# Two stacks of recurrent token mixers, gated experts and convolutional feed-forward layers

A Trainium2 kernel in raw Bass, and a series of changes to it. Each change is traced through the code, then its result is given.

The kernel carries 256 tokens of width 1024 through two stacks of layers, keeping `x` and `h` on chip as feature-major tiles and streaming weight chunks through a ring of ten units. PE computes projections and token mixing into eight PSUM banks, ScalarE evacuates banks and evaluates table functions, and VectorE does convolution taps, products and scans. Working tensors are columns of one `arena`, handed out by `Arena.take` and reused after `join()`. Each `Engine.do` returns a semaphore and count; the tokens passed as `after` become waits, and V, S and G also wait for their own previous count before every step. `join()` makes the next step of each of PE, V, S and G wait for the last step of all four.

## The inputs

The reference program's inputs, by name, type and shape:

~~~text
x: float32 [1, 256, 1024]
c: float32 [1, 1024]
norm_mix_g: float32 [2, 1024]
norm_ffn_g: float32 [2, 1024]
final_norm_g: float32 [1024]
w_ada: float32 [2, 1024, 6144]
b_ada: float32 [2, 6144]
w_in: float32 [2, 1024, 3336]
conv_w: float32 [2, 4, 768]
conv_b: float32 [2, 768]
ssd_dt_bias: float32 [2, 8]
ssd_a_log: float32 [2, 8]
ssd_d: float32 [2, 8]
ssd_norm_g: float32 [2, 512]
hgrn_lower_bounds: float32 [2, 256]
hgrn_norm_g: float32 [2, 256]
w_out: float32 [2, 1024, 1024]
w_grp: float32 [2, 1024, 4]
b_grp: float32 [2, 4]
w_exp: float32 [2, 1024, 32]
b_exp: float32 [2, 32]
w_gate: float32 [2, 32, 1024, 256]
w_up: float32 [2, 32, 1024, 256]
w_down: float32 [2, 32, 256, 1024]
c_2: float32 [1, 1024]
ada_w_2: float32 [2, 1024, 6144]
ada_b_2: float32 [2, 6144]
norm_g_2: float32 [2, 4, 1024]
ffn_w_up_2: float32 [2, 1024, 5632]
ffn_conv_w_2: float32 [2, 3, 5632]
ffn_conv_b_2: float32 [2, 5632]
ffn_w_down_2: float32 [2, 2816, 1024]
rg_w_in_2: float32 [1, 1024, 2048]
rg_conv_w_2: float32 [1, 4, 1024]
rg_conv_b_2: float32 [1, 1024]
rg_wa_2: float32 [1, 4, 256, 256]
rg_ba_2: float32 [1, 1024]
rg_wx_2: float32 [1, 4, 256, 256]
rg_bx_2: float32 [1, 1024]
rg_lambda_2: float32 [1, 1024]
rg_w_out_2: float32 [1, 1024, 1024]
gla_w_in_2: float32 [1, 1024, 3088]
gla_w_alpha_2: float32 [1, 16, 512]
gla_b_alpha_2: float32 [1, 512]
gla_norm_g_2: float32 [1, 256]
gla_w_out_2: float32 [1, 1024, 1024]
~~~

## The kernel

This version passes the check below. Parts that the changes do not touch are left out, as marked.

~~~python
from contextlib import ExitStack
import numpy as np
import concourse.bass as bass
from concourse import mybir
F32 = mybir.dt.float32
U32 = mybir.dt.uint32
ALU = mybir.AluOpType
ACT = mybir.ActivationFunctionType
AX = mybir.AxisListType
P = 128
D = 1024
T = 256
KT = D // P
DEPTH = 2
EPS = 1e-6
SSD_HEADS, SSD_GROUPS, SSD_CONV = 8, 2, 4
HEAD = 64
HG_HEADS = RET_HEADS = 4
N_GROUPS, PER_GROUP = 4, 8
N_EXPERTS = N_GROUPS * PER_GROUP
FE = D // 4
GATE_FLOOR = 1e-30
TANH_FLOOR = 1e-19
LN_SHIFT = 2.0 ** 40
RG_BLOCKS, RG_CONV, RG_C = 4, 4, 8.0
GLA_HEADS, GLA_DK, GLA_DV, GLA_RANK, GLA_TAU = 4, 128, 256, 16, 16.0
D_FF = ((8 * D // 3 + 127) // 128) * 128
FT = D_FF // P
FFN_CONV = 3
TRI = T + P
LEVELS = [1, 2, 4, 8, 16, 32, 64]
BIG = 1e30
GROUP_SLOTS = 128
N_SLOTS = N_GROUPS * GROUP_SLOTS
COLS = {
# ... lines 36 to 52 left out
N_COLS = _at
UNIT = 2048
IN_WIDTHS = [512, 264, 512, 512, 512, 512, 512]
# ... lines 56 to 72 left out
class Engine:
    def __init__(self, sem, in_order):
        self.sem, self.in_order = sem, in_order
        self.count, self.steps, self.held = 0, [], []
    def last(self):
        return (self.sem, self.count)
    def do(self, emit, *after):
        waits = [a for a in after if a is not None] + self.held
        self.held = []
        if self.in_order:
            waits.append(self.last())
        self.count += 1
        self.steps.append(([w for w in waits if w[1] > 0], emit))
        return (self.sem, self.count)
    def pad_to(self, count):
        assert count >= self.count, (count, self.count)
        if count > self.count:
            sem, now = self.sem, self.count
            self.steps.append(([(sem, now)], ("pad", count - now)))
            self.count = count
    def play(self, eng):
        self.play_steps(eng, self.steps, [])
# ... lines 95 to 120 left out
def two_stacks_kernel(nc, weights, table, x_in, out):
    with ExitStack() as ctx:
        def sb(name, cols):
            return ctx.enter_context(nc.sbuf_tensor(name, [P, cols], F32))
        def sem(name):
            return ctx.enter_context(nc.semaphore(name))
        RING_UNITS = 10
# ... lines 128 to 139 left out
        overflow = ctx.enter_context(nc.sbuf_tensor("overflow", [P, 1], mybir.dt.int32))
        banks = [ctx.enter_context(nc.psum_tensor(f"bank{i}", [P, 512], F32)) for i in range(8)]
        s_table, s_x, s_out = sem("s_table"), sem("s_x"), sem("s_out")
        s_ring = [sem(f"s_ring{i}") for i in range(RING_UNITS)]
        ADA_BANK = 2
        PE = Engine(sem("s_tensor"), False)
        V = Engine(sem("s_vector"), True)
        S = Engine(sem("s_scalar"), True)
        G = Engine(sem("s_gpsimd"), True)
        TABLE, X_IN = (s_table, 16), (s_x, 16)
        def col(name, i=0, n=1, parts=P):
            o = OFFSET[name] + i
            return tab[0:parts, o:o + n]
        def join():
            ends = [e.last() for e in (PE, V, S, G)]
            for e in (PE, V, S, G):
                e.held = e.held + ends
        class Arena:
            def __init__(self):
                self.at = 0
            def take(self, *shape):
                n = int(np.prod(shape))
                ap = arena[:, self.at:self.at + n]
                self.at += n
                assert self.at <= 17408, self.at
                if len(shape) == 2:
                    return ap.rearrange("p (a b) -> p a b", b=shape[1])
                if len(shape) == 3:
                    return ap.rearrange("p (a b c) -> p a b c", b=shape[1], c=shape[2])
                return ap
        def tt(e, o, a, b, op, *after):
            return e.do(lambda g: g.tensor_tensor(o, a, b, op), *after)
        def ts(e, o, a, s1, s2, op0, op1, *after):
            if s2 is None:
                return e.do(lambda g: g.tensor_scalar(o, a, s1, None, op0), *after)
            return e.do(lambda g: g.tensor_scalar(o, a, s1, s2, op0, op1), *after)
        def stt(o, a, s, b, op0, op1, *after):
            return V.do(lambda g: g.scalar_tensor_tensor(out=o, in0=a, scalar=s, in1=b, op0=op0, op1=op1), *after)
        def recip(o, a, *after):
            return V.do(lambda g: g.reciprocal(o, a), *after)
        def act(o, a, func, *after, scale=1.0, bias=None):
            b = bias if bias is not None else 0.0
            if bias is None and func != ACT.Copy:
                b = col("zero", parts=a.shape[0])
                if a.shape[0] != P:
                    pass
            return S.do(lambda g: g.activation(o, a, func, bias=b, scale=scale), *after)
        def copy(e, o, a, *after):
            if e is S:
                return S.do(lambda g: g.activation(o, a, ACT.Copy, bias=0.0, scale=1.0), *after)
            return e.do(lambda g: g.tensor_copy(o, a), *after)
# ... lines 191 to 208 left out
        def consumed_step(chunk, token):
            assert consumed[chunk] in (None, token), (chunk, consumed[chunk], token)
            consumed[chunk] = token
            return token
        def weight(name, l, i):
            k = taken[0]
            if k == len(order):
                place_chunk((name, l, i))
            assert order[k] == (name, l, i), (order[k], name, l, i)
            taken[0] += 1
            start, n, _ = where[k]
            return ring[:, start:start + n], (s_ring[k % RING_UNITS], 16 * (k // RING_UNITS + 1)), k
        class Banks:
            def __init__(self, ids):
                self.ids, self.n, self.free = ids, 0, {i: None for i in ids}
            def take(self):
                i = self.ids[self.n % len(self.ids)]
                self.n += 1
                return i, banks[i], self.free[i]
        def run(steps):
            for _ in steps:
                pass
        def features(*args, **kw):
            run(feature_steps(*args, **kw))
        def tokens(*args, **kw):
            run(token_steps(*args, **kw))
        def chunk_features(name, l, i, *args, **kw):
            yield from feature_steps(*(args[0:1] + weight(name, l, i) + args[1:]), **kw)
        def chunk_tokens(name, l, i, *args, **kw):
            yield from token_steps(*(args[0:1] + weight(name, l, i) + args[1:]), **kw)
        def feature_steps(rot, w, landed, chunk, ncols, rhs, nk, evacuate, ready=None):
            wv = w.rearrange("p (k n) -> p k n", k=nk)
            tiles = -(-ncols // P)
            done = None
            for m0 in range(0, tiles, 2):
# ... lines 244 to 257 left out
                yield
        def token_steps(rot, w, landed, chunk, rhs, evacuate, ready=None):
            wv = w.rearrange("p (k n) -> p k n", k=KT)
            for b in range(2):
                i, bank, free = rot.take()
                def emit(g, b=b, bank=bank):
                    for k in range(KT):
                        ins = g.matmul(bank[:, :], rhs[:, k, b * P:(b + 1) * P], wv[:, k, :],
                                       start=(k == 0), stop=(k == KT - 1))
                    return ins
                done = PE.do(emit, landed, free, ready)
                if b == 1:
                    consumed_step(chunk, done)
                rot.free[i] = evacuate(b, bank[:, :], done)
                yield
        def causal_conv(bank, out, done, weight_of, bias_of, taps, free=None):
            for j in range(2):
                first = act(out[j], bank[:, j, :], ACT.Identity, done, free, scale=weight_of(j, taps - 1),
                            bias=bias_of(j))
            for j in range(2):
                for tap in range(taps - 2, -1, -1):
                    d = taps - 1 - tap
                    last = stt(out[j][:, d:], bank[:, j, 0:T - d], weight_of(j, tap), out[j][:, d:],
                               ALU.mult, ALU.add, first)
            return last
        def inverse_rms(src, tiles, ones, sq, bank, width, *after):
            for k in tiles:
                if k % 2:
                    q = act(sq[:, k, :], src[:, k, :], ACT.Square, *after)
                else:
                    q = tt(V, sq[:, k, :], src[:, k, :], src[:, k, :], ALU.mult, *after)
                done = PE.do(lambda g, k=k: g.matmul(bank[:, 0:T], ones, sq[:, k, :], start=(k == tiles[0]),
                                                     stop=(k == tiles[-1])), q, *after)
            act(rstd_tmp[:, :], bank[:, 0:T], ACT.Ln, done, V.last(), scale=1.0 / width, bias=col("eps"))
            return act(rstd[:, :], rstd_tmp[:, :], ACT.Exp, scale=-0.5)
        ones = col("ones", 0, P)
        ones_head = col("ones_head", 0, P)
        ident = col("ident", 0, P)
        def modulated_norm(mod, gain, shift_at, scale_at):
            join()
            a = Arena()
            sq = a.take(KT, T)
            gain1 = small[:, 0:8]
            g1 = stt(gain1, mod[:, scale_at:scale_at + 8], col("one"), gain, ALU.add, ALU.mult)
            r = inverse_rms(x, list(range(KT)), ones, sq, banks[0], D)
            for k in range(KT):
                m = stt(h[:, k, :], x[:, k, :], gain1[:, k:k + 1], rstd[:, :], ALU.mult, ALU.mult, r)
                last = act(h[:, k, :], h[:, k, :], ACT.Identity, m, bias=mod[:, shift_at + k:shift_at + k + 1])
            return last
        class Modulations:
            def __init__(self, chunks):
                self.chunks, self.bank = chunks, None
                self.begun = 0
                self.scaled = self.summed = None
                self.acc_free, self.bank_free = [None, None], None
            def step(self):
                if self.begun == len(self.chunks):
                    return
                name, l, i, c_at, bias = self.chunks[self.begun]
                self.add_bias()
                w, landed, chunk = weight(name, l, i)
                wv = w.rearrange("p (k n) -> p k n", k=KT)
                p = self.begun % 2
                acc = ada_acc[:, 512 * p:512 * p + 512]
                for k in range(KT):
                    c_k = c_act[:, c_at + k:c_at + k + 1]
                    if k == 0:
                        done = ts(V, acc, wv[:, k, :], c_k, None, ALU.mult, None, landed, self.acc_free[p])
                    else:
                        done = stt(acc, wv[:, k, :], c_k, acc, ALU.mult, ALU.add)
                consumed_step(chunk, done)
                self.sum_rows()
                self.scaled = (acc, p, 4 * self.begun, bias, done)
                self.begun += 1
# ... lines 332 to 335 left out
                    def emit(g):
                        for m in range(4):
                            ins = g.matmul(bank[:, m:m + 1], acc[:, m * P:(m + 1) * P], col("one"),
                                           start=True, stop=True)
                        return ins
# ... lines 341 to 343 left out
            def add_bias(self):
                if self.summed is not None:
                    bank, dst, bias, done = self.summed
                    self.bank_free = tt(V, mods[:, dst:dst + 4], bank[:, 0:4], bias, ALU.add, done)
                    self.summed = None
            def through(self, layer, chunks):
                while self.begun < 12 * layer + chunks:
                    self.step()
                self.settle()
            def settle(self):
                self.add_bias()
                self.sum_rows()
                self.add_bias()
            def state(self):
                return (self.begun, self.scaled, self.summed, list(self.acc_free), self.bank_free)
            def restore(self, state):
                self.begun, self.scaled, self.summed, acc_free, self.bank_free = state
                self.acc_free = list(acc_free)
        class Background:
            def __init__(self, *steps):
                self.steps = list(steps)
            def step(self, n=1):
                while n and self.steps:
                    try:
                        next(self.steps[0])
                        n -= 1
                    except StopIteration:
                        self.steps.pop(0)
            def finish(self):
                while self.steps:
                    self.step()
        def weighted_values(bank, rows, cols, v, g384, *after):
            def emit(g):
                g.matmul(bank[rows, cols:cols + T], v[0], g384[:, 0:T], start=True, stop=False)
                return g.matmul(bank[rows, cols + P:cols + T], v[1], g384[:, T:TRI], start=False, stop=True)
            return PE.do(emit, *after)
        def leveled_scores(q, k, cum, heads, nt, a, rot, beside, *after):
            scores = a.take(4, TRI)
            expo2, both2 = a.take(2, nt * T), a.take(2, nt * T)
# ... lines 383 to 426 left out
            def views(n):
                seg = dict(n=nt * T // (2 * halves[n]), t=2 * halves[n])
                flat = [v.rearrange("p n t -> p (n t)").rearrange("p (n t) -> p n t", **seg) for v in (cum, q, k)]
                return flat + [expo2[:, n % 2, :].rearrange("p (n t) -> p n t", **seg),
                               both2[:, n % 2, :].rearrange("p (n t) -> p n t", **seg)]
# ... lines 432 to 438 left out
            def factors(n, e, read):
                half = halves[n]
                _, qv, kv, ev, bv = views(n)
                tt(V, bv[:, :, 0:half], kv[:, :, 0:half], ev[:, :, 0:half], ALU.mult, e, read)
                return tt(V, bv[:, :, half:], qv[:, :, half:], ev[:, :, half:], ALU.mult)
# ... lines 444 to 446 left out
            for n in range(len(halves)):
# ... lines 448 to 451 left out
                waiting = products(both_v, both_v, halves[n] == P, w)
                mask = level_mask[:, n * P:(n + 1) * P] if halves[n] < P else None
                read[n % 2] = PE.last()
                e = e_next
                beside()
            place(waiting, mask)
            return scores, V.last()
        def head_norm_gate(src_bank, dst, gain, ones_m, width, gate, sq, o, sum_bank, tiles, *after):
            for n in tiles:
                s = copy(S, o[:, n, :], src_bank[:, n, :], *after)
            for n in tiles:
                tt(V, sq[:, n, :], o[:, n, :], o[:, n, :], ALU.mult, s)
                done = PE.do(lambda g, n=n: g.matmul(sum_bank[:, 0:T], ones_m, sq[:, n, :], start=True, stop=True),
                             V.last(), S.last())
                act(rstd_tmp[:, :], sum_bank[:, 0:T], ACT.Ln, done, V.last(), scale=1.0 / width, bias=col("eps"))
                r = act(rstd[:, :], rstd_tmp[:, :], ACT.Exp, scale=-0.5)
                stt(o[:, n, :], o[:, n, :], gain(n), rstd[:, :], ALU.mult, ALU.mult, r)
                tt(V, dst(n), o[:, n, :], gate[:, n, :], ALU.mult)
        ada = Modulations([(name, l, i, 8 * which, col(("b_ada", "b_ada_2")[which], 48 * l + 4 * i, 4))
                           for name, l, which in (("ada", 0, 0), ("ada", 1, 0), ("ada_2", 0, 1), ("ada_2", 1, 1))
                           for i in range(12)])
        ada.bank = banks[2]
        def ada_until(layer):
            if ada.begun < 12 * layer:
                ada.step()
        def token_mixer(l, mod, h_ready):
            join()
            a = Arena()
            mixed = a.take(KT, T)
            conv = a.take(6, T)
            silu_z, sig_hg, silu_rg = a.take(4, T), a.take(2, T), a.take(2, T)
            v_tok, xs_tok = a.take(2, 512), a.take(2, 512)
            hq, hk, cum_f = a.take(2, T), a.take(2, T), a.take(2, T)
            rq, rk = a.take(2, T), a.take(2, T)
            dt_u, dt_e, dt, cum = a.take(T), a.take(T), a.take(T), a.take(T)
            log_f, ones_row = a.take(2, T), a.take(T)
            V.do(lambda g: g.memset(ones_row, 1.0))
            rot, pair = Banks([0, 1]), Banks([6, 7])
            def convolve(base):
                def evacuate(m0, bank, done):
                    m = base + m0
                    f = causal_conv(bank, [conv[:, m + j, :] for j in range(2)], done,
                                    lambda j, tap: col("conv_w", (l * SSD_CONV + tap) * 6 + m + j),
                                    lambda j: col("conv_b", l * 6 + m + j), SSD_CONV)
                    act(conv[:, base + m0:base + m0 + 2, :], conv[:, base + m0:base + m0 + 2, :], ACT.Silu, f)
                    return f
                return evacuate
            neg_a = lower[0:8, 4 * DEPTH:4 * DEPTH + 1]
            conv_bc = convolve(4)
            def bc_dt(m0, bank, done):
                if m0 == 0:
                    return conv_bc(0, bank, done)
                act(neg_a, col("a_log", l, parts=8), ACT.Exp)
                u = ts(V, dt_u[0:8, :], bank[0:8, 0, :], col("dt_bias", l, parts=8), None, ALU.add, None, done)
                z = stt(dt_e[0:8, :], dt_u[0:8, :], -1.0, dt_u[0:8, :], ALU.mult, ALU.max, S.last())
                act(dt_e[0:8, :], dt_e[0:8, :], ACT.Exp, z, scale=-1.0)
                z = act(dt_e[0:8, :], dt_e[0:8, :], ACT.Ln, bias=col("one", parts=8))
                stt(dt[0:8, :], dt_u[0:8, :], 0.0, dt_e[0:8, :], ALU.max, ALU.add, z)
                ts(V, dt_e[0:8, :], dt[0:8, :], neg_a, -1.0, ALU.mult, ALU.mult)
                V.do(lambda g: g.tensor_tensor_scan(cum[0:8, :], ones_row[0:8, :], dt_e[0:8, :], 0.0,
                                                    ALU.mult, ALU.add))
                return u
            def hf_hq(m0, bank, done):
# ... lines 515 to 521 left out
                ts(V, hk[:, :, :], hk[:, :, :], -1.0, 1.0, ALU.mult, ALU.add)
                g_ = act(log_f[:, :, :], log_f[:, :, :], ACT.Ln, g_, scale=LN_SHIFT)
                ts(V, log_f[:, :, :], log_f[:, :, :], -float(np.log(LN_SHIFT)), None, ALU.add, None, g_)
                for j in range(2):
                    V.do(lambda g, j=j: g.tensor_tensor_scan(cum_f[:, j, :], ones_row, log_f[:, j, :], 0.0,
                                                             ALU.mult, ALU.add))
                return f
            run(chunk_features("in", l, 1, rot, 264, h, KT, bc_dt, h_ready))
            run(chunk_features("in", l, 0, rot, 512, h, KT, convolve(0)))
            beside = Background(
                chunk_features("in", l, 5, rot, 512, h, KT,
                               lambda m0, bank, done: copy(S, silu_z[:, m0:m0 + 2, :], bank, done)),
                chunk_features("in", l, 2, rot, 512, h, KT, hf_hq),
                chunk_tokens("in", l, 3, rot, h, lambda b, bank, done: copy(S, v_tok[:, b, :], bank, done)),
                chunk_features("in", l, 4, rot, 512, h, KT,
                               lambda m0, bank, done: copy(S, (rq, rk)[m0 // 2][:, :, :], bank, done)),
                chunk_features("in", l, 6, rot, 512, h, KT,
                               lambda m0, bank, done: copy(S, (sig_hg, silu_rg)[m0 // 2][:, :, :], bank, done)))
            mark = a.at
            score = a.take(2, TRI)
            dec, gmat = a.take(2, TRI), a.take(2, TRI)
            cols8 = a.take(4, 8)
            sq, o = a.take(4, T), a.take(4, T)
            conv_ready = [S.last(), V.last()]
            def turn_cols(g):
                for n, (src, b) in enumerate(((cum, 0), (cum, 1), (dt, 0), (dt, 1))):
                    ins = g.matmul(banks[3][:, n * 8:(n + 1) * 8], src[0:8, b * P:(b + 1) * P], ident[0:8, 0:8],
                                   start=True, stop=True)
                return ins
            turned = PE.do(turn_cols, *conv_ready)
            copy(V, cols8[:, :, :].rearrange("p a b -> p (a b)"), banks[3][:, 0:32], turned)
            beside.step()
            for grp in range(2):
                r = slice(64 * grp, 64 * grp + 64)
                i, bank, free = pair.take()
                def emit(g, r=r, bank=bank):
                    g.matmul(bank[:, 0:T], conv[r, 4, 0:P], conv[r, 5, :], start=True, stop=True)
                    return g.matmul(bank[:, T:TRI], conv[r, 4, P:T], conv[r, 5, P:T], start=True, stop=True)
# ... lines 560 to 563 left out
                def emit(g):
                    for m in range(4):
                        ins = g.transpose(bank[:, m * P:(m + 1) * P], conv[:, m, b * P:(b + 1) * P], ident)
                    return ins
# ... lines 568 to 593 left out
            for n in range(SSD_HEADS):
                grp, s2 = n // 4, n % 2
                spread_cum(n + 2)
                e_next = decay(n + 1) if n + 1 < SSD_HEADS else None
                stt(gmat[:, s2, 0:T], score[:, grp, 0:T], cols8[:, 2, n:n + 1], dec[:, s2, 0:T],
                    ALU.mult, ALU.mult, e, g_free[s2])
                d = stt(gmat[:, s2, T:TRI], score[:, grp, T:TRI], cols8[:, 3, n:n + 1], dec[:, s2, T:TRI],
                        ALU.mult, ALU.mult)
                rows = slice(64 * (n % 2), 64 * (n % 2) + 64)
                beside.step()
                g_free[s2] = weighted_values(banks[4 + n // 4], rows, (n // 2 % 2) * T,
                                             [xs_tok[:, b, n * HEAD:(n + 1) * HEAD] for b in range(2)],
                                             gmat[:, s2, :], d, xs_ready)
                if n % 2:
                    ada_until(1)
                e = e_next
            done = PE.last()
            act(silu_z[:, :, :], silu_z[:, :, :], ACT.Silu)
            for m in range(4):
                stt(o[:, m, :], conv[:, m, :], col("ssd_d", 4 * l + m),
                    banks[4 + m // 2][:, (m % 2) * T:(m % 2 + 1) * T], ALU.mult, ALU.add, done)
                out_read = tt(V, o[:, m, :], o[:, m, :], silu_z[:, m, :], ALU.mult, S.last())
            beside.step()
            for grp in range(2):
                r = inverse_rms(o, [2 * grp, 2 * grp + 1], ones, sq, banks[3], 256, V.last(), S.last())
                for m in (2 * grp, 2 * grp + 1):
                    stt(mixed[:, m, :], o[:, m, :], col("ssd_norm_g", 4 * l + m), rstd[:, :],
                        ALU.mult, ALU.mult, r)
            beside.finish()
            act(silu_rg[:, :, :], silu_rg[:, :, :], ACT.Silu)
            act(sig_hg[:, :, :], sig_hg[:, :, :], ACT.Sigmoid)
            join()
            a.at = mark
            scores, done = leveled_scores(hq, hk, cum_f, [(n // 2, 64 * (n % 2), 64) for n in range(4)], 2, a,
                                          pair, lambda: ada_until(1))
            for n in range(HG_HEADS):
                rows = slice(64 * (n % 2), 64 * (n % 2) + 64)
                last = weighted_values(banks[4], rows, (n // 2) * T,
                                       [v_tok[:, b, n * HEAD:(n + 1) * HEAD] for b in range(2)],
                                       scores[:, n, :], done, out_read)
            sq, o = a.take(2, T), a.take(2, T)
            head_norm_gate(banks[4][:, :].rearrange("p (a t) -> p a t", t=T), lambda n: mixed[:, 4 + n, :],
                           lambda n: col("hgrn_norm_g", 2 * l + n), ones_head, HEAD, sig_hg, sq, o, banks[3],
                           (0, 1), last)
            join()
            a.at = mark
            ra, rb = a.take(2, T), a.take(2, T)
            cos = col("cos", 0, T).unsqueeze(1).broadcast_to([P, 2, T])
# ... lines 642 to 671 left out
                def add(m0, bank, done, c=c):
                    for j in range(2):
                        m = 4 * c + m0 + j
                        r = stt(x[:, m, :], bank[:, j, :], mod[:, 16 + m:17 + m], x[:, m, :],
                                ALU.mult, ALU.add, done)
                    return r
                run(chunk_features("out", l, c, rot, 512, mixed, KT, add, ready))
        def moe(l, mod):
# ... lines 680 to 685 left out
            X = AX.X
# ... lines 687 to 695 left out
            def reduce(o, i, op):
                return V.do(lambda g: g.tensor_reduce(o, i, X, op))
# ... lines 698 to 760 left out
                        def turn_h(g, b=b, c=c, bank=bank):
                            for k in range(4):
                                ins = g.transpose(bank[:, k * P:(k + 1) * P],
                                                  h[:, 4 * c + k, b * P:(b + 1) * P], ident)
                            return ins
# ... lines 766 to 769 left out
                    def gather(g, k=k, bank=bank):
                        g.matmul(bank[:, :], h_tok[:, 0, k * P:(k + 1) * P], pick[:, 0, :], start=True, stop=False)
                        return g.matmul(bank[:, :], h_tok[:, 1, k * P:(k + 1) * P], pick[:, 1, :],
                                        start=False, stop=True)
# ... lines 774 to 805 left out
                        def gate_up(g, lo, hi, wv=wv, p=p, grp=grp):
                            for k in range(lo, hi):
                                ins = g.matmul(banks[4 + p][:, :], gath[:, k, grp * P:(grp + 1) * P], wv[:, k, :],
                                               start=(k == 0), stop=(k == KT - 1))
                            return ins
# ... lines 811 to 813 left out
                        def turn_hid(g, q=q):
                            for f in range(2):
                                ins = g.transpose(banks[6 + q][:, f * P:(f + 1) * P], hid[:, q, f * P:(f + 1) * P],
                                                  ident)
                            return ins
# ... lines 819 to 857 left out
            def dense_experts():
# ... lines 859 to 861 left out
                def turn(g):
                    for b in range(2):
                        ins = g.transpose(banks[1][0:32, b * P:(b + 1) * P], cmb[:, b, :], ident)
                    return ins
# ... lines 866 to 883 left out
                for e in range(N_EXPERTS + 1):
                    if e < N_EXPERTS:
# ... lines 886 to 888 left out
                        wv = w.rearrange("p (k n) -> p k n", k=KT)
                        def half(g, bank, base, wv=wv):
                            for m in range(2):
                                for k in range(KT):
# ... lines 893 to 924 left out
            PRELUDE, V_PRELUDE, V_STEPS = 24, 40, 16
# ... lines 926 to 928 left out
            def beside_expert(e):
                V.pad_to(v_start + V_PRELUDE + V_STEPS * e)
                if ada.begun < ada_end and e % 2 == 1:
                    ada.step()
# ... lines 933 to 951 left out
            for m in range(KT):
                stt(x[:, m, :], banks[m // 2][:, (m % 2) * T:(m % 2 + 1) * T], mod[:, 40 + m:41 + m], x[:, m, :],
                    ALU.mult, ALU.add, PE.last())
        def gated_residual(mod, y, gain, gate_at, sq):
            col2 = small[:, 8:16]
            tt(V, col2, mod[:, gate_at:gate_at + 8], gain, ALU.mult)
# ... lines 958 to 961 left out
        def project_out(name, src, y):
            rot = Banks([0, 1, 2, 3])
            for c in range(2):
                w, landed, chunk = weight(name, 0, c)
                features(rot, w, landed, chunk, 512, src, KT,
                         lambda m0, bank, done, c=c: copy(S, y[:, 4 * c + m0:4 * c + m0 + 2, :], bank, done))
        def rglru(l, h_ready):
            join()
            a = Arena()
            xc, gate = a.take(KT, T), a.take(KT, T)
            r_, i_, decay, mult = a.take(KT, T), a.take(KT, T), a.take(KT, T), a.take(KT, T)
            sp = small[:, 16:32]
            rot = Banks([0, 1, 2, 3])
            lam = col("rg_lambda", 0, KT)
            d = stt(sp[:, 0:8], lam, -1.0, lam, ALU.mult, ALU.max)
            act(sp[:, 0:8], sp[:, 0:8], ACT.Exp, d, scale=-1.0)
            d = act(sp[:, 0:8], sp[:, 0:8], ACT.Ln, bias=col("one"))
            ts(V, sp[:, 8:16], lam, -1.0, 0.0, ALU.mult, ALU.max, d)
            tt(V, sp[:, 8:16], sp[:, 8:16], sp[:, 0:8], ALU.add)
            ts(V, sp[:, 0:8], sp[:, 8:16], -RG_C, None, ALU.mult, None)
            ts(V, sp[:, 8:16], sp[:, 8:16], RG_C, None, ALU.mult, None)
            def convolve(m0, bank, done, c):
                m = 4 * c + m0
                return causal_conv(bank, [xc[:, m + j, :] for j in range(2)], done,
                                   lambda j, tap: col("rg_conv_w", tap * KT + m + j),
                                   lambda j: col("rg_conv_b", m + j), RG_CONV)
            for c in range(2):
                w, landed, chunk = weight("rg_in", 0, 2 + c)
                features(rot, w, landed, chunk, 512, h, KT,
                         lambda m0, bank, done, c=c: convolve(m0, bank, done, c), h_ready)
            conv_done = V.last()
            gw, g_landed, g_chunk = weight("rg_gates", 0, 0)
            gv = gw.rearrange("p (w b k n) -> p w b k n", w=2, b=RG_BLOCKS, k=2)
            for which, (dst, bias) in enumerate(((r_, "rg_ba"), (i_, "rg_bx"))):
                for b in range(RG_BLOCKS):
                    i, bank, free = rot.take()
                    def emit(g, which=which, b=b, bank=bank):
                        for m in range(2):
                            for k in range(2):
                                ins = g.matmul(bank[:, m * T:(m + 1) * T], gv[:, which, b, k, m * P:(m + 1) * P],
                                               xc[:, 2 * b + k, :], start=(k == 0), stop=(k == 1))
                        return ins
                    done = PE.do(emit, g_landed, conv_done, free)
                    for m in range(2):
                        rot.free[i] = act(dst[:, 2 * b + m, :], bank[:, m * T:(m + 1) * T], ACT.Sigmoid, done,
                                          bias=col(bias, 2 * b + m))
            consumed[g_chunk] = PE.last()
            gates = Background(*[chunk_features(
                "rg_in", 0, c, rot, 512, h, KT,
                lambda m0, bank, done, c=c: copy(S, gate[:, 4 * c + m0:4 * c + m0 + 2, :], bank, done))
                for c in range(2)])
            gates.step(2)
            for m in range(KT):
                act(decay[:, m, :], r_[:, m, :], ACT.Exp, scale=sp[:, m:m + 1])
                e = act(mult[:, m, :], r_[:, m, :], ACT.Tanh, scale=sp[:, 8 + m:9 + m])
            tt(V, i_[:, :, :], i_[:, :, :], xc[:, :, :], ALU.mult, e)
            gates.finish()
            d = ts(V, r_[:, :, :], mult[:, :, :], 2.0, TANH_FLOOR, ALU.mult, ALU.max, e)
            act(r_[:, :, :], r_[:, :, :], ACT.Ln, d)
            e = act(mult[:, :, :], mult[:, :, :], ACT.Ln, bias=col("one"))
            d = tt(V, mult[:, :, :], r_[:, :, :], mult[:, :, :], ALU.subtract, e)
            e = act(mult[:, :, :], mult[:, :, :], ACT.Exp, d, scale=0.5)
            act(gate[:, :, :], gate[:, :, :], ACT.Gelu_apprx_tanh)
            tt(V, i_[:, :, :], i_[:, :, :], mult[:, :, :], ALU.mult, e)
            for m in range(KT):
                V.do(lambda g, m=m: g.tensor_tensor_scan(r_[:, m, :], decay[:, m, :], i_[:, m, :], 0.0,
                                                         ALU.mult, ALU.add))
            tt(V, xc[:, :, :], gate[:, :, :], r_[:, :, :], ALU.mult, S.last())
            join()
            project_out("rg_out", xc, decay)
            return decay, mult
        def gla(l, h_ready):
            join()
            a = Arena()
            q, k, cum = a.take(4, T), a.take(4, T), a.take(4, T)
            v_tok, silu_r = a.take(2, D), a.take(KT, T)
            z = a.take(T)
            lgt = a.take(4, T)
# ... lines 1040 to 1043 left out
            def z_product(g):
                for kk in range(KT):
                    ins = g.matmul(banks[4][0:GLA_RANK, 0:T], w_z[:, kk, :], h[:, kk, :],
                                   start=(kk == 0), stop=(kk == KT - 1))
                return ins
# ... lines 1049 to 1060 left out
            ab = a.take(4, T)
            d = stt(ab[:, :, :], lgt[:, :, :], -1.0, lgt[:, :, :], ALU.mult, ALU.max)
            act(ab[:, :, :], ab[:, :, :], ACT.Exp, d, scale=-1.0)
            d = act(ab[:, :, :], ab[:, :, :], ACT.Ln, bias=col("one"))
            stt(lgt[:, :, :], lgt[:, :, :], 0.0, ab[:, :, :], ALU.min, ALU.subtract, d)
            ts(V, lgt[:, :, :], lgt[:, :, :], 1.0 / GLA_TAU, None, ALU.mult, None)
            for m in range(4):
                V.do(lambda g, m=m: g.tensor_tensor_scan(cum[:, m, :], ones_row, lgt[:, m, :], 0.0,
                                                         ALU.mult, ALU.add))
            w, landed, chunk = weight("gla_in", 0, 1)
            features(rot, w, landed, chunk, 512, h, KT,
                     lambda m0, bank, done: copy(S, k[:, m0:m0 + 2, :], bank, done))
            w, landed, chunk = weight("gla_in", 0, 0)
            features(rot, w, landed, chunk, 512, h, KT,
                     lambda m0, bank, done: S.do(lambda g: g.activation(
                         q[:, m0:m0 + 2, :], bank, ACT.Copy, bias=0.0, scale=GLA_DK ** -0.5), done))
            beside = Background(*[chunk_tokens(
                "gla_in", 0, 2 + c, rot, h,
                lambda b, bank, done, c=c: copy(S, v_tok[:, b, 512 * c:512 * (c + 1)], bank, done))
                for c in range(2)], *[chunk_features(
                    "gla_in", 0, 4 + c, rot, 512, h, KT,
                    lambda m0, bank, done, c=c: copy(S, silu_r[:, 4 * c + m0:4 * c + m0 + 2, :], bank, done))
                    for c in range(2)])
            pair = Banks([6, 7])
            pair.free[6] = V.last()
            qk_ready = S.last()
            scores, done = leveled_scores(q, k, cum, [(n, 0, P) for n in range(4)], 4, a, pair,
                                          beside.step, qk_ready)
            beside.finish()
            act(silu_r[:, :, :], silu_r[:, :, :], ACT.Silu)
            o = h
            out_free = [S.last(), PE.last()]
            for n in range(GLA_HEADS):
                for j in range(2):
                    m = 2 * n + j
                    last = weighted_values(banks[m // 2], slice(0, P), j * T,
                                           [v_tok[:, b, m * P:(m + 1) * P] for b in range(2)],
                                           scores[:, n, :], done, *out_free)
                copy(S, o[:, 2 * n:2 * n + 2, :], banks[n][:, :].rearrange("p (a t) -> p a t", t=T), last)
            join()
            sq = v_tok.rearrange("p a b -> p (a b)").rearrange("p (a b) -> p a b", b=T)
            for n in range(GLA_HEADS):
                r = inverse_rms(o, [2 * n, 2 * n + 1], ones, sq, banks[4], GLA_DV, V.last(), S.last())
                for j in range(2):
                    m = 2 * n + j
                    stt(o[:, m, :], o[:, m, :], col("gla_norm_g", j), rstd[:, :], ALU.mult, ALU.mult, r)
                    tt(V, o[:, m, :], o[:, m, :], silu_r[:, m, :], ALU.mult)
            join()
            y = arena[:, 0:2048].rearrange("p (a b) -> p a b", b=T)
            project_out("gla_out", o, y)
            return y, sq
        def conv_ffn(l, h_ready):
            join()
            a = Arena()
            y, sq = a.take(KT, T), a.take(KT, T)
            act_t = a.take(FT, T)
            tmp = a.take(2, 4, T)
            rot = Banks([0, 1, 3, 4, 5, 6, 7])
            buf_free = [None, None]
            for c in range(FT // 2):
                w, landed, chunk = weight("ffn_up", l, c)
                buf = tmp[:, c % 2, :, :]
                def convolve(m0, bank, done, c=c, buf=buf):
                    m = (0 if m0 == 0 else FT) + 2 * c
                    f = causal_conv(bank, [buf[:, m0 + j, :] for j in range(2)], done,
                                    lambda j, tap: col("ffn_conv_w", (l * FFN_CONV + tap) * 2 * FT + m + j),
                                    lambda j: col("ffn_conv_b", l * 2 * FT + m + j), FFN_CONV, buf_free[c % 2])
                    if m0 == 0:
                        act(buf[:, 0:2, :], buf[:, 0:2, :], ACT.Gelu_apprx_tanh, f)
                    else:
                        buf_free[c % 2] = tt(V, act_t[:, 2 * c:2 * c + 2, :], buf[:, 0:2, :], buf[:, 2:4, :],
                                             ALU.mult, S.last())
                    return f
                features(rot, w, landed, chunk, 512, h, KT, convolve, h_ready)
                ada.step()
            ready = V.last()
            for m in range(KT):
                w, landed, chunk = weight("ffn_down", l, m)
                features(rot, w, landed, chunk, P, act_t, FT,
                         lambda m0, bank, done, m=m: copy(S, y[:, m:m + 1, :], bank, done), ready)
            return y, sq
        for which, name in ((0, "c"), (1, "c_2")):
            act(c_act[:, 8 * which:8 * which + 8], col(name, 0, 8), ACT.Silu, TABLE)
        lb, tmp4 = col("hgrn_lb", 0, 4), lower[:, 8:16]
        tt(V, tmp4[:, 0:2], lb[:, 0:2], lb[:, 2:4], ALU.max, TABLE)
        tt(V, lower[:, 0:2], lb[:, 0:2], tmp4[:, 0:2], ALU.subtract)
        d = tt(V, lower[:, 2:4], lb[:, 2:4], tmp4[:, 0:2], ALU.subtract)
        d = act(lower[:, 0:4], lower[:, 0:4], ACT.Exp, d)
        tt(V, tmp4[:, 0:2], lower[:, 0:2], lower[:, 2:4], ALU.add, d)
        recip(tmp4[:, 2:4], tmp4[:, 0:2])
# ... lines 1151 to 1199 left out
        def _(eng):
            PE.play(eng)
        @block.vector
        def _(eng):
            V.play(eng)
        @block.scalar
        def _(eng):
            S.play(eng)
        @block.gpsimd
        def _(eng):
            G.play(eng)
    return order
def kernel(**inputs):
# ... lines 1213 to 1215 left out
    def columns(a):
        return a.reshape(-1, P).T
    def chunk(w):
        return w.reshape(-1, P, w.shape[1]).transpose(1, 0, 2).reshape(P, -1)
    def wide(a):
        return np.pad(a, ((0, P - a.shape[0]), (0, 0)))
# ... lines 1222 to 1228 left out
    angle = (np.arange(T, dtype=np.float32)[None, :] * np.tile(freq, 4)[:, None]).astype(np.float64)
# ... lines 1230 to 1265 left out
    def by_halves(cols):
        return cols.reshape(RET_HEADS, 2, half).transpose(1, 0, 2).reshape(-1)
# ... lines 1268 to 1302 left out
    w_ap = nc.dram_tensor("weights", (P * sum(sizes.values()),), F32, kind="ExternalInput").ap()
    t_ap = nc.dram_tensor("table", table.shape, F32, kind="ExternalInput").ap()
    x_ap = nc.dram_tensor("x_t", x_t.shape, F32, kind="ExternalInput").ap()
    o_ap = nc.dram_tensor("y_t", (P, KT * T), F32, kind="ExternalOutput").ap()
# ... lines 1307 to 1317 left out
~~~

## The check

Each version is built for the chip and then run in the instruction-level simulator with its race detector on. The run must end, and the outputs must be finite and agree with the reference within bounds. A version can fail by a data race (a PSUM bank conflict among them), a semaphore race, a deadlock, NaN or inf, wrong values, a read of memory that it has not written, or a refusal by the build. The simulator fills memory that was never written with NaN and refuses most reads of bytes that still belong to an earlier tile.

## Change 1, to the kernel above

~~~diff
--- before.py
+++ after.py
@@ -1017,8 +1017,8 @@
             tt(V, i_[:, :, :], i_[:, :, :], xc[:, :, :], ALU.mult, e)
             gates.finish()
             d = ts(V, r_[:, :, :], mult[:, :, :], 2.0, TANH_FLOOR, ALU.mult, ALU.max, e)
-            act(r_[:, :, :], r_[:, :, :], ACT.Ln, d)
-            e = act(mult[:, :, :], mult[:, :, :], ACT.Ln, bias=col("one"))
+            act(mult[:, :, :], mult[:, :, :], ACT.Ln, bias=col("one"))
+            e = act(r_[:, :, :], r_[:, :, :], ACT.Ln, d)
             d = tt(V, mult[:, :, :], r_[:, :, :], mult[:, :, :], ALU.subtract, e)
             e = act(mult[:, :, :], mult[:, :, :], ACT.Exp, d, scale=0.5)
             act(gate[:, :, :], gate[:, :, :], ACT.Gelu_apprx_tanh)
~~~

The change swaps the two `Ln` activations in `rglru`, so that the one on `mult` is issued first and the one on `r_`, which carries the wait on `d`, second. Two things are to be checked: whether the subtraction that waits on `e` follows both `Ln` writes, and whether the in-place `Ln` on `mult` starts only after the `ts` that produces `d` has read `mult`.

Both `Ln` passes run on `S`, which is in order: `do` makes each step wait for the engine's previous count. `e` is now the token of the `Ln` on `r_`, the second of the two, so reaching it means the `Ln` on `mult` is complete as well. The subtraction that takes `e` follows both writes.

`d = ts(V, r_[:, :, :], mult[:, :, :], 2.0, TANH_FLOOR, ALU.mult, ALU.max, e)` reads all 8 × 256 = 2048 columns of `mult` on VectorE. `act(mult[:, :, :], mult[:, :, :], ACT.Ln, bias=col("one"))` overwrites the same columns and passes no token, so it waits only on ScalarE's previous count. ScalarE's newest knowledge of VectorE arrived through PE: the `Sigmoid` passes wait on `done`, whose matmuls waited on `conv_done`.

VectorE issues two steps after `conv_done`, the `i_` product and then the `ts`. ScalarE is therefore two counts short of the read. Once the gate copies are done it may write ln(1 + tanh) into `mult` while `ts` is still reading the tanh, or has yet to start. The wait on `d` stands on the next activation, behind the write it would have to hold.

Verdict: it fails with a data race.

Result: the version failed with a data race.

~~~text
RaceCondition: Single-core race (core 0)
WRITE(arena) without proper synchronization with prior op READ(arena) which is DVE instruction #1001, but this WRITE is only synchronized with DVE instructions through #999.
Prior Instruction I-12471 : DVE TensorScalarPtr wait:S[s_vector]>=1794 out=[dt.float32@arena_set+4096:[[17408, 128], [1, 2048]]] in=[dt.float32@arena_set+10240:[[17408, 128], [1, 2048]], 2, 0.0000000000000000001] op0=AluOpType.mult reverse0=False op1=AluOpType.max reverse1=False apply_transpose=False is_tensor_scalar_addr=False is_scalar_tensor_tensor=False is_tensor_tensor_scan=False negate_second_output=False  update:S[s_vector]++1
[cut]
~~~

## Change 2, to the kernel above

~~~diff
--- before.py
+++ after.py
@@ -620,8 +620,6 @@
                     stt(mixed[:, m, :], o[:, m, :], col("ssd_norm_g", 4 * l + m), rstd[:, :],
                         ALU.mult, ALU.mult, r)
             beside.finish()
-            act(silu_rg[:, :, :], silu_rg[:, :, :], ACT.Silu)
-            act(sig_hg[:, :, :], sig_hg[:, :, :], ACT.Sigmoid)
             join()
             a.at = mark
             scores, done = leveled_scores(hq, hk, cum_f, [(n // 2, 64 * (n % 2), 64) for n in range(4)], 2, a,
@@ -981,10 +979,15 @@
             ts(V, sp[:, 0:8], sp[:, 8:16], -RG_C, None, ALU.mult, None)
             ts(V, sp[:, 8:16], sp[:, 8:16], RG_C, None, ALU.mult, None)
             def convolve(m0, bank, done, c):
-                m = 4 * c + m0
-                return causal_conv(bank, [xc[:, m + j, :] for j in range(2)], done,
-                                   lambda j, tap: col("rg_conv_w", tap * KT + m + j),
-                                   lambda j: col("rg_conv_b", m + j), RG_CONV)
+                for j in range(2):
+                    m = 4 * c + m0 + j
+                    w = lambda tap: col("rg_conv_w", tap * KT + m)
+                    f = act(xc[:, m, :], bank[:, j, :], ACT.Identity, done, V.last(), scale=w(3),
+                            bias=col("rg_conv_b", m))
+                    for tap in (2, 1, 0):
+                        s = 3 - tap
+                        f = stt(xc[:, m, s:], bank[:, j, 0:T - s], w(tap), xc[:, m, s:], ALU.mult, ALU.add, f)
+                return f
             for c in range(2):
                 w, landed, chunk = weight("rg_in", 0, 2 + c)
                 features(rot, w, landed, chunk, 512, h, KT,
~~~

The change removes the `Silu` on `silu_rg` and the `Sigmoid` on `sig_hg` from `token_mixer`, and inlines the convolution in `rglru` with a wait on `V.last()` before each first pass. Two things are to be checked: whether `sig_hg` and `silu_rg` hold activated values when they are used as gates, and whether ScalarE and VectorE never read one `bank` at the same time in `convolve`.

`copy(S, (sig_hg, silu_rg)[m0 // 2][:, :, :], bank, done)` is an `ACT.Copy`, so it leaves raw projections in both buffers. By the end of `beside.finish()` the last of these copies has been issued. From there to `head_norm_gate` the code joins, calls `leveled_scores(hq, hk, cum_f, ...)` and issues four `weighted_values`, none of which takes `sig_hg`. `head_norm_gate` then runs `tt(V, dst(n), o[:, n, :], gate[:, n, :], ALU.mult)` with `sig_hg` as `gate`. The deleted `Sigmoid` stood between copy and product. Tiles 4 and 5 of `mixed` are now scaled by x where sigmoid(x) belongs: -2 in place of 0.119, a change of sign and of size. `silu_rg` likewise loses its `Silu`.

In the inlined `convolve`, each activation waits on `V.last()`. For `j = 1` that is the third tap of `j = 0`, and each tap waits on `f`, its own half's activation or the preceding tap. ScalarE and VectorE therefore alternate on `bank`, with the same taps 2, 1, 0 and shifts 1, 2, 3.

The convolution is ordered and equal in value. The ungated product still flows through `mixed` and the `out` projection into `x`.

Verdict: it gives wrong values.

Result: the version gave wrong values.

~~~text
output 0 (1, 256, 1024): relative error 1.083e+00 (under 2e-2 is asked for); farthest at (0, 30, 536): 7.55642557144165 for -4.25206184387207
~~~

## Change 3, to the kernel above

~~~diff
--- before.py
+++ after.py
@@ -981,10 +981,15 @@
             ts(V, sp[:, 0:8], sp[:, 8:16], -RG_C, None, ALU.mult, None)
             ts(V, sp[:, 8:16], sp[:, 8:16], RG_C, None, ALU.mult, None)
             def convolve(m0, bank, done, c):
-                m = 4 * c + m0
-                return causal_conv(bank, [xc[:, m + j, :] for j in range(2)], done,
-                                   lambda j, tap: col("rg_conv_w", tap * KT + m + j),
-                                   lambda j: col("rg_conv_b", m + j), RG_CONV)
+                for j in range(2):
+                    m = 4 * c + m0 + j
+                    w = lambda tap: col("rg_conv_w", tap * KT + m)
+                    f = act(xc[:, m, :], bank[:, j, :], ACT.Identity, done, scale=w(3),
+                            bias=col("rg_conv_b", m))
+                    for tap in (2, 1, 0):
+                        s = 3 - tap
+                        f = stt(xc[:, m, s:], bank[:, j, 0:T - s], w(tap), xc[:, m, s:], ALU.mult, ALU.add, f)
+                return f
             for c in range(2):
                 w, landed, chunk = weight("rg_in", 0, 2 + c)
                 features(rot, w, landed, chunk, 512, h, KT,
~~~

The change replaces the `causal_conv` call in `rglru` with an inline loop that runs each half's activation and then that half's taps. Two things are to be checked: whether the activation reading `bank[:, 1, :]` is kept apart from the VectorE taps reading `bank[:, 0, :]` of the same PSUM bank, and whether the returned `f` covers every read of `bank` before it is reused.

`bank` holds both halves, 2 × 256 fp32 values, which is one 2048-byte PSUM bank. For `j = 0` ScalarE reads `bank[:, 0, :]` and returns `f`; the first tap on VectorE waits on that `f`, and the next two follow by VectorE's own count. For `j = 1` the activation receives `done`, a PE token, and ScalarE's own previous count. No VectorE count is among its waits, and of ScalarE's steps the taps of `j = 0` wait only on the first activation.

So once the first activation completes, two instructions are released together: ScalarE reading `bank[:, 1, :]` into `xc[:, 1, :]`, and VectorE reading `bank[:, 0, 0:255]` for `xc[:, 0, 1:]`. The Trainium skill's PSUM page says two engines on one bank and quadrant at once collide even when both read and their columns differ. Here both cover all 128 partitions.

The returned `f` is the last tap of `j = 1`. VectorE's order puts all six taps at or before it, and it follows the second activation, which follows the first. All eight reads of `bank` precede its release; the collision lies inside the evacuation.

Verdict: it fails with a data race.

Result: the version failed with a data race.

~~~text
PsumBankConflict: PSUM bank conflict (core 0): DVE READ(bank0) and the earlier Activation READ(bank0) both use PSUM bank 0, partitions 0-31, and nothing orders them: the earlier instruction is Activation instruction #355 and engine DVE is only synchronized with Activation instructions through #354. Two engines may not access one 2048-byte PSUM bank within the same 32-partition quadrant at the same time, reads included and whether or not their bytes overlap (here partitions 0-127 on Activation and 0-127 on DVE): the bank is one single-ported RAM per partition and the hardware does not arbitrate. On trn2 the NEFF runs to completion and NRT reports TRAINIUM_NC_ERROR_TYPE_PSUM_COLLISION (NRT_EXEC_COMPLETED_WITH_ERR, code 1004), a colliding read can return corrupted data and a colliding Activation or DVE write is mostly dropped; measured for every pairing of a PE write, an Activation read or write and a DVE read or write in one block, clean across quadrants and across banks. Order the two with a semaphore wait, or put them on different banks. (neuron-cc's scheduler fences such pairs, in a pass concourse does not run; Tile serializes the accesses to each PSUM bank.)
[cut]
~~~

## Change 4, to the kernel above

~~~diff
--- before.py
+++ after.py
@@ -288,8 +288,8 @@
                     q = tt(V, sq[:, k, :], src[:, k, :], src[:, k, :], ALU.mult, *after)
                 done = PE.do(lambda g, k=k: g.matmul(bank[:, 0:T], ones, sq[:, k, :], start=(k == tiles[0]),
                                                      stop=(k == tiles[-1])), q, *after)
-            act(rstd_tmp[:, :], bank[:, 0:T], ACT.Ln, done, V.last(), scale=1.0 / width, bias=col("eps"))
-            return act(rstd[:, :], rstd_tmp[:, :], ACT.Exp, scale=-0.5)
+            root = act(rstd_tmp[:, :], bank[:, 0:T], ACT.Sqrt, done, V.last(), scale=1.0 / width, bias=col("eps"))
+            return recip(rstd[:, :], rstd_tmp[:, :], root)
         ones = col("ones", 0, P)
         ones_head = col("ones_head", 0, P)
         ident = col("ident", 0, P)
@@ -463,9 +463,10 @@
                 tt(V, sq[:, n, :], o[:, n, :], o[:, n, :], ALU.mult, s)
                 done = PE.do(lambda g, n=n: g.matmul(sum_bank[:, 0:T], ones_m, sq[:, n, :], start=True, stop=True),
                              V.last(), S.last())
-                act(rstd_tmp[:, :], sum_bank[:, 0:T], ACT.Ln, done, V.last(), scale=1.0 / width, bias=col("eps"))
-                r = act(rstd[:, :], rstd_tmp[:, :], ACT.Exp, scale=-0.5)
-                stt(o[:, n, :], o[:, n, :], gain(n), rstd[:, :], ALU.mult, ALU.mult, r)
+                root = act(rstd_tmp[:, :], sum_bank[:, 0:T], ACT.Sqrt, done, V.last(), scale=1.0 / width,
+                           bias=col("eps"))
+                r = recip(rstd[:, :], rstd_tmp[:, :], root)
+                stt(o[:, n, :], o[:, n, :], gain(n), rstd[:, :], ALU.mult, ALU.mult)
                 tt(V, dst(n), o[:, n, :], gate[:, n, :], ALU.mult)
         ada = Modulations([(name, l, i, 8 * which, col(("b_ada", "b_ada_2")[which], 48 * l + 4 * i, 4))
                            for name, l, which in (("ada", 0, 0), ("ada", 1, 0), ("ada_2", 0, 1), ("ada_2", 1, 1))
~~~

The change computes `rstd` in `inverse_rms` and `head_norm_gate` as a ScalarE `Sqrt` followed by a VectorE `recip`, in place of `Ln` and `Exp`, and returns or orders by VectorE's token. Two things are to be checked: whether every reader of `rstd` is ordered after the `recip`, and whether each `Sqrt` overwrites `rstd_tmp` only after the previous `recip` has read it.

`recip` and `stt` are both `V.do`, and `V` is in order, so every step waits for VectorE's previous count. The consumers of `rstd` in `modulated_norm`, the SSD norm of `token_mixer`, `head_norm_gate` and `gla` are `stt` calls issued after the `recip`. They follow it even where `head_norm_gate` drops `r` from the call, and `inverse_rms` returns the `recip` token itself. The next `recip` overwrites `rstd` after those reads by the same order.

Each `Sqrt` on ScalarE takes `done, ..., V.last()`, evaluated when the call is made. Any earlier `recip` already has a count at or below that value, so its read of `rstd_tmp` is finished before the overwrite. The `recip` in turn waits on `root`, so it reads the new contents.

`root` also remains ScalarE's reader of the sum bank. In `head_norm_gate` the following matmul waits on `S.last()`, which is at least `root`, before writing `sum_bank` again. In value, 1/sqrt(v) equals exp(-0.5 ln v), and `col("eps")` is added inside the `Sqrt`, so the reciprocal is taken of a positive number.

Verdict: it passes the check.

Result: the version passed the check.

## Change 5, to the kernel above

~~~diff
--- before.py
+++ after.py
@@ -1121,10 +1121,20 @@
                 w, landed, chunk = weight("ffn_up", l, c)
                 buf = tmp[:, c % 2, :, :]
                 def convolve(m0, bank, done, c=c, buf=buf):
-                    m = (0 if m0 == 0 else FT) + 2 * c
-                    f = causal_conv(bank, [buf[:, m0 + j, :] for j in range(2)], done,
-                                    lambda j, tap: col("ffn_conv_w", (l * FFN_CONV + tap) * 2 * FT + m + j),
-                                    lambda j: col("ffn_conv_b", l * 2 * FT + m + j), FFN_CONV, buf_free[c % 2])
+                    firsts = []
+                    for j in range(2):
+                        m = (0 if m0 == 0 else FT) + 2 * c + j
+                        firsts.append(act(buf[:, m0 + j, :], bank[:, j, :], ACT.Identity, done, buf_free[c % 2],
+                                          scale=col("ffn_conv_w", (l * FFN_CONV + 2) * 2 * FT + m),
+                                          bias=col("ffn_conv_b", l * 2 * FT + m)))
+                    for j in range(2):
+                        m = (0 if m0 == 0 else FT) + 2 * c + j
+                        d = buf[:, m0 + j, :]
+                        for tap in (1, 0):
+                            s = 2 - tap
+                            f = stt(d[:, s:], bank[:, j, 0:T - s],
+                                    col("ffn_conv_w", (l * FFN_CONV + tap) * 2 * FT + m), d[:, s:],
+                                    ALU.mult, ALU.add, firsts[1])
                     if m0 == 0:
                         act(buf[:, 0:2, :], buf[:, 0:2, :], ACT.Gelu_apprx_tanh, f)
                     else:
~~~

The change writes `causal_conv` out inline in `conv_ffn`, collecting the two first-pass tokens in `firsts` and making every tap wait on `firsts[1]`. Two things are to be checked: whether the column indices, shifts and tap order equal those of `causal_conv`, and whether the waits on `buf_free[c % 2]` and `firsts[1]` keep every write of `buf` and read of `bank` in order.

`FFN_CONV` is 3, so `causal_conv` used tap 2 for the first pass, then taps 1 and 0 with shifts `d` of 1 and 2. The inline code takes `(l * FFN_CONV + 2) * 2 * FT + m` for the first pass and loops `for tap in (1, 0)` with `s = 2 - tap`, again 1 and 2. `m` now includes `j`: `2 * c + j` for the first pair of tiles and `FT + 2 * c + j`, with `FT` 22, for the second. Those are the columns the old `m + j` named, and the bias column uses the same `m`.

Both activations take `done` and `buf_free[c % 2]`, the token of the product that read this half of `tmp` two chunks earlier, so that read ends before `buf` is written. Every tap waits on `firsts[1]`. ScalarE is in order, so this covers `firsts[0]`: both ScalarE reads of `bank` end before any VectorE read begins.

The returned `f` is the fourth tap, and VectorE's order puts the other three before it. All six reads of `bank` precede it, and the `Gelu_apprx_tanh` that takes `f` finds both tiles finished.

Verdict: it passes the check.

Result: the version passed the check.

## Change 6, to the kernel above

~~~diff
--- before.py
+++ after.py
@@ -536,7 +536,8 @@
                 chunk_features("in", l, 4, rot, 512, h, KT,
                                lambda m0, bank, done: copy(S, (rq, rk)[m0 // 2][:, :, :], bank, done)),
                 chunk_features("in", l, 6, rot, 512, h, KT,
-                               lambda m0, bank, done: copy(S, (sig_hg, silu_rg)[m0 // 2][:, :, :], bank, done)))
+                               lambda m0, bank, done: act((sig_hg, silu_rg)[m0 // 2][:, :, :], bank,
+                                                          (ACT.Sigmoid, ACT.Silu)[m0 // 2], done)))
             mark = a.at
             score = a.take(2, TRI)
             dec, gmat = a.take(2, TRI), a.take(2, TRI)
@@ -608,7 +609,6 @@
                     ada_until(1)
                 e = e_next
             done = PE.last()
-            act(silu_z[:, :, :], silu_z[:, :, :], ACT.Silu)
             for m in range(4):
                 stt(o[:, m, :], conv[:, m, :], col("ssd_d", 4 * l + m),
                     banks[4 + m // 2][:, (m % 2) * T:(m % 2 + 1) * T], ALU.mult, ALU.add, done)
~~~

The change applies `Sigmoid` and `Silu` while evacuating `sig_hg` and `silu_rg` in `token_mixer`, and removes the later `Silu` on `silu_z`. Two things are to be checked: whether `silu_z` holds its activated values when it multiplies `o`, and whether `sig_hg` and `silu_rg` are each activated exactly once before they are used as gates.

`silu_z` is filled by the first generator of `beside` with `copy(S, silu_z[:, m0:m0 + 2, :], bank, done)`, a plain `ACT.Copy` of the projection. Its reader is `out_read = tt(V, o[:, m, :], o[:, m, :], silu_z[:, m, :], ALU.mult, S.last())`. The deleted `act(silu_z[:, :, :], silu_z[:, :, :], ACT.Silu)` stood just before that loop. The wait on `S.last()` orders the copy, yet the factor is now z in place of z·sigmoid(z): -1 where -0.269 belongs. All four SSD tiles of `o` take it, ahead of their norm.

For the other gates, the last generator now applies `(ACT.Sigmoid, ACT.Silu)[m0 // 2]` while evacuating. After `beside.finish()` the lines `act(silu_rg[:, :, :], silu_rg[:, :, :], ACT.Silu)` and `act(sig_hg[:, :, :], sig_hg[:, :, :], ACT.Sigmoid)` still run. Each buffer is activated twice: `sig_hg` is confined between 0.5 and 0.731, and a `silu_rg` input of 1 gives 0.493 where 0.731 belongs.

No wait is lost, so nothing races. The raw `silu_z` product comes first in program order, the doubled gates corrupt later mixer outputs, and both errors go through `mixed` into `x`.

Verdict: it gives wrong values.

Result: the version gave wrong values.

~~~text
output 0 (1, 256, 1024): relative error 9.307e-01 (under 2e-2 is asked for); farthest at (0, 90, 766): 5.784317970275879 for -4.441526412963867
~~~

## Change 7, on top of change 5

~~~diff
--- before.py
+++ after.py
@@ -1115,31 +1115,25 @@
             y, sq = a.take(KT, T), a.take(KT, T)
             act_t = a.take(FT, T)
             tmp = a.take(2, 4, T)
-            rot = Banks([0, 1, 3, 4, 5, 6, 7])
-            buf_free = [None, None]
+            rot = Banks([0, 1, 3, 4])
+            rot2 = [0, None, None]
             for c in range(FT // 2):
                 w, landed, chunk = weight("ffn_up", l, c)
                 buf = tmp[:, c % 2, :, :]
                 def convolve(m0, bank, done, c=c, buf=buf):
-                    firsts = []
                     for j in range(2):
                         m = (0 if m0 == 0 else FT) + 2 * c + j
-                        firsts.append(act(buf[:, m0 + j, :], bank[:, j, :], ACT.Identity, done, buf_free[c % 2],
-                                          scale=col("ffn_conv_w", (l * FFN_CONV + 2) * 2 * FT + m),
-                                          bias=col("ffn_conv_b", l * 2 * FT + m)))
-                    for j in range(2):
-                        m = (0 if m0 == 0 else FT) + 2 * c + j
+                        w = lambda tap: col("ffn_conv_w", (l * FFN_CONV + tap) * 2 * FT + m)
                         d = buf[:, m0 + j, :]
+                        f = act(d, bank[:, j, :], ACT.Identity, done, V.last(), scale=w(2),
+                                bias=col("ffn_conv_b", l * 2 * FT + m))
                         for tap in (1, 0):
                             s = 2 - tap
-                            f = stt(d[:, s:], bank[:, j, 0:T - s],
-                                    col("ffn_conv_w", (l * FFN_CONV + tap) * 2 * FT + m), d[:, s:],
-                                    ALU.mult, ALU.add, firsts[1])
+                            f = stt(d[:, s:], bank[:, j, 0:T - s], w(tap), d[:, s:], ALU.mult, ALU.add, f)
                     if m0 == 0:
                         act(buf[:, 0:2, :], buf[:, 0:2, :], ACT.Gelu_apprx_tanh, f)
                     else:
-                        buf_free[c % 2] = tt(V, act_t[:, 2 * c:2 * c + 2, :], buf[:, 0:2, :], buf[:, 2:4, :],
-                                             ALU.mult, S.last())
+                        tt(V, act_t[:, 2 * c:2 * c + 2, :], buf[:, 0:2, :], buf[:, 2:4, :], ALU.mult, S.last())
                     return f
                 features(rot, w, landed, chunk, 512, h, KT, convolve, h_ready)
                 ada.step()
~~~

The change narrows `rot` in `conv_ffn` to four banks, replaces `buf_free` with a wait on `V.last()` before each first pass, and runs each half's taps directly after its activation. Two things are to be checked: whether `V.last()` covers the last VectorE read of `buf` and keeps the two engines off one `bank`, and whether the returned `f` frees each bank only after all its reads.

Each first pass takes `V.last()`, evaluated when `act` is called. For chunk `c` the product of chunk `c - 2`, VectorE's last read of the same half of `tmp`, was issued earlier, so its count is at or below that value and `buf` is free. For `j = 1`, `V.last()` is the second tap of `j = 0`, so ScalarE reads `bank[:, 1, :]` after VectorE has left the bank. The taps of each half wait on that half's activation through `f`. The two engines alternate on one bank. The in-place `Gelu_apprx_tanh` touches only `buf`, and the final product waits on `S.last()`, which lies behind it in ScalarE's order.

The returned `f` is the second tap of `j = 1`. VectorE's order puts all four taps at or before it, and it follows the second activation, which follows the first. All six reads of `bank` precede the token, so four banks in `rot` reuse as safely as seven.

Inside `convolve`, `w` is a local lambda called at once, so `features` still receives the weight view. Taps, shifts and columns equal those of the version it starts from, and `rot2` is never read.

Verdict: it passes the check.

Result: the version passed the check.
